# Two attention layers with a dense FFN and a top-2 expert FFN

A Trainium2 kernel in raw Bass, and a series of changes to it. Each change is traced through the code, then its result is given.

The kernel runs two attention layers, a dense FFN and a mixture of eight experts over 256 tokens, with one instruction stream per engine and semaphores between them. Weights stream through four-slot rings, `up_ring` and `dn_ring`; ACT and DVE split each piece into a high and a low part, and PE forms each product from three matmuls. The expert FFN is a loop of jobs of 96 token slots: `pick` builds a selection matrix, `gather` collects the tokens, and `result` copies the job's output into `m_y`. Pool saves each job but the last to `y_rows` and marks every save with an instruction on `tick` that raises `y_saved`. During the last job Pool gathers the saved rows back into `y_first` and `y_second`, DVE adds them to `h` with their weights, and PE scatters the last job's output straight from `m_y`.

## The inputs

The reference program's inputs, by name, type and shape:

~~~text
x: float32 [1, 256, 1024]
a_norm_w: float32 [1, 1024]
a_w_in: float32 [1, 1024, 2120]
a_q_norm_w: float32 [1, 128]
a_k_norm_w: float32 [1, 128]
a_w_out: float32 [1, 1024, 1024]
kv_norm_w: float32 [1024]
kv_w: float32 [1024, 2048]
b_norm_w: float32 [1, 1024]
b_w_q: float32 [1, 1024, 1024]
b_w_out: float32 [1, 1024, 1024]
ffn_norm_w: float32 [2, 1024]
dense_w_gate_up: float32 [1, 1024, 5632]
dense_w_down: float32 [1, 2816, 1024]
moe_router_w: float32 [1, 1024, 8]
moe_w_gate_up: float32 [1, 8, 1024, 5632]
moe_w_down: float32 [1, 8, 2816, 1024]
~~~

## The kernel

This version passes the check below. Parts that the changes do not touch are left out, as marked.

~~~python
import concourse.bass as bass
from concourse import mybir
from concourse.alu_op_type import AluOpType as ALU
from contextlib import ExitStack
P = 128
TOK = 256
NT = TOK // P
DM = 1024
KD = DM // P
HD = 128
NH = 8
NKV = 2
GROUP = NH // NKV
IH, ID = 8, 64
A_IN = 2120
C_K, C_V, C_QI, C_KI, C_WI = 1024, 1280, 1536, 2048, 2112
TOPK = 64
F = 2816
FSTEP = 256
STEPS = F // FSTEP
NEXP = 8
SLOTS = 96
CHUNKS = -(-TOK // SLOTS)
JOBS = NEXP * CHUNKS
RING = 4
EPS = 1e-6
SCALE = HD ** -0.5
NOT_CAUSAL = -1.0e38
TAKEN = -2.0e38
MASKED = -1.0e30
NO_SLOT = -1.0e4
K_ID, K_BEFORE, K_AFTER, K_ONES, K_IMASK, K_SLOT, K_COS, K_SIN = 0, 128, 256, 384, 512, 768, 864, 896
K_EPS, K_ROW = 928, 929
K_END = 945
NORM_A, NORM_F0, NORM_F1, NORM_KV, NORM_B = range(5)
T_IN, T_OUT, T_DENSE = 0, 5, 7
T_BQ, T_BK, T_BV, T_BO = T_DENSE + STEPS, T_DENSE + STEPS + 2, T_DENSE + STEPS + 4, T_DENSE + STEPS + 6
T_MOE = T_BO + 2
GROUPS = (STEPS + 1) // 2
IN_COLS = [(C_QI, 512), (C_KI, 72), (C_K, 512), (0, 512), (512, 512)]
def program(nc, x, a_norm_w, a_w_in, a_q_norm_w, a_k_norm_w, a_w_out, kv_norm_w, kv_w, b_norm_w,
# ... lines 42 to 44 left out
    ACT = mybir.ActivationFunctionType
    AX = mybir.AxisListType
    ctx = ExitStack()
    with ctx:
        def sb(name, shape, dt=f32):
            return ctx.enter_context(nc.sbuf_tensor(name, shape, dt))
        def sem(name):
            return ctx.enter_context(nc.semaphore(name))
# ... lines 53 to 86 left out
        rows_i = sb("rows_i", [P, 2, NT], i32)
        tick = sb("tick", [1, 1])[:, :]
        y_rows = nc.dram_tensor("y_rows", (JOBS * SLOTS, DM), f32, kind="Internal").ap()
        ident, before, after = cst[:, K_ID:K_ID + P], cst[:, K_BEFORE:K_BEFORE + P], cst[:, K_AFTER:K_AFTER + P]
# ... lines 91 to 95 left out
        sin = cst[:, K_SIN:K_SIN + 32].rearrange("p (t f) -> p t f", t=NT)
        pj_rest = work[:, 0:NT * (A_IN - DM)].rearrange("p (t c) -> p t c", t=NT)
        def proj(c, cols):
            return u[:, :, c:c + cols] if c < DM else pj_rest[:, :, c - DM:c - DM + cols]
        scratch = dn_ring[:, :, :].rearrange("p s c -> p (s c)")
        at = [0]
        def take(n):
            at[0] += n
            assert at[0] <= RING * 2048
            return scratch[:, at[0] - n:at[0]]
# ... lines 106 to 123 left out
        def two_heads(v):
            return v.rearrange("p (h c) -> p h c", h=2)
# ... lines 126 to 137 left out
        route_T = work[0:NEXP, 0:TOK]
        m_y = q_flat[0:SLOTS, 0:DM]
        m_u = q_flat[:, DM:DM + KD * SLOTS]
        m_u_hi = uT_hi[:, :, :].rearrange("p k t -> p (k t)")[:, 0:KD * SLOTS]
        m_u_lo = uT_lo[:, :, :].rearrange("p k t -> p (k t)")[:, 0:KD * SLOTS]
        m_hT_hi = hid_hi[:, 0:4 * SLOTS].rearrange("p (f c) -> p f c", f=4)
        m_hT_lo = hid_lo[:, 0:4 * SLOTS].rearrange("p (f c) -> p f c", f=4)
        y_first = u
        y_second = up_ring[:, (T_MOE + 7) % RING, 0:NT * DM].rearrange("p (t c) -> p t c", t=NT)
        pair = [ctx.enter_context(nc.psum_tensor(f"pair{i}", [P, 1024], f32)) for i in range(4)]
        tile_bank = (0, 1, 7)
# ... lines 149 to 165 left out
        qk_T, qk_T_sb = sem("qk_T"), sem("qk_T_sb")
        logits_ps, rowmax_done, exp_done, prob_done = sem("logits_ps"), sem("rowmax_done"), sem("exp_done"), sem("prob_done")
        probT_ps, probT_sb = sem("probT_ps"), sem("probT_sb")
        o_ps, o_h, o_l = sem("o_ps"), sem("o_h"), sem("o_l")
        res_ps = sem("res_ps")
        dve_chain = sem("dve_chain")
        silu_done, hid_raw, hid_h, hid_l = sem("silu_done"), sem("hid_raw"), sem("hid_h"), sem("hid_l")
        bk_sb, bq_sb = sem("bk_sb"), sem("bq_sb")
        z_ps, z_log, keep_raw, keep_done = sem("z_ps"), sem("z_log"), sem("keep_raw"), sem("keep_done")
        after_ps, expo_done, stick_raw, stick_done = sem("after_ps"), sem("expo_done"), sem("stick_raw"), sem("stick_done")
        v_ps, v_sb = sem("v_ps"), sem("v_sb")
        routeT_ps, routeT_sb = sem("routeT_ps"), sem("routeT_sb")
        route_ps, route_top, route_exp, sel_done = sem("route_ps"), sem("route_top"), sem("route_exp"), sem("sel_done")
        rank_ps, jobs_known = sem("rank_ps"), sem("jobs_known")
        e_silu, e_raw, e_hT, e_hT_h, e_hT_l = sem("e_silu"), sem("e_raw"), sem("e_hT"), sem("e_hT_h"), sem("e_hT_l")
        e_y_act, e_y_dve = sem("e_y_act"), sem("e_y_dve")
        e_pick, e_pickT, e_pickT_sb = sem("e_pick"), sem("e_pickT"), sem("e_pickT_sb")
        e_gather, e_u, e_u_h, e_u_l = sem("e_gather"), sem("e_u"), sem("e_u_h"), sem("e_u_l")
        e_scatter, e_added, out_done = sem("e_scatter"), sem("e_added"), sem("out_done")
        y_out, y_saved, tick_done = sem("y_out"), sem("y_saved"), sem("tick_done")
        y_zero, y_cleared = sem("y_zero"), sem("y_cleared")
        y_in_first = [sem(f"y_in_first{t}") for t in range(NT)]
        y_in_second = [sem(f"y_in_second{t}") for t in range(NT)]
        row_step = sem("row_step")
        block = ctx.enter_context(nc.Block())
        def up_tile(n, cols=512):
            return up_ring[:, n % RING, 0:KD * cols].rearrange("p (k c) -> p k c", k=KD)
        def ffn_up(s):
            return up_ring[:, s, :].rearrange("p (k g c) -> p k g c", k=KD, g=2)
        def ffn_dn(s):
            return dn_ring[:, s, :].rearrange("p (b n) -> p b n", b=2)
        def up_arrived(n):
            return 16 * sum(2 if T_DENSE <= m < T_DENSE + STEPS else 1 for m in range(n % RING, n + 1, RING))
        def dn_arrived(n):
            return 16 * (n // RING + 1)
        def job_arrived(first, i, k, before_jobs, transfers):
            slot = [(first + j) % RING for j in range(STEPS)]
            return k * (16 * transfers * slot.count(slot[i])) + (before_jobs + 16 * transfers * slot[:i + 1].count(slot[i]))
        def job_up_arrived(i, k):
            last = max(n for n in range(T_MOE) if n % RING == (T_MOE + i) % RING)
            return job_arrived(T_MOE, i, k, up_arrived(last), 2)
        def job_dn_arrived(i, k):
            last = max(n for n in range(STEPS) if n % RING == (STEPS + i) % RING)
            return job_arrived(STEPS, i, k, dn_arrived(last), 1)
        def job_free(first, i, k):
            last_user = i - RING if i >= RING else max(range(i, STEPS, RING)) - STEPS
            return k * (2 * STEPS) + 2 * (first + last_user + 1)
        FIRST = 3
        DN_LATE = 2
        def tile_cols(i):
            return 512 if i % STEPS < STEPS - 1 else FSTEP
        def hidden_blocks(g):
            return 4 if g % GROUPS < GROUPS - 1 else 2
        def silu_group(i):
            if i == STEPS + 1:
                return GROUPS
            return i // 2 if i % 2 and i <= STEPS else None
        def hidden_group(i):
            if i == STEPS + 2:
                return GROUPS
            return i // 2 - 1 if i % 2 == 0 and 2 <= i <= STEPS + 1 else None
        def job_piece(first, i, p, k):
            return k * (2 * STEPS) + (2 * (first + i) + p)
        def buffer(ring, n, cols):
            return ring[:, n % 2, 0:cols]
        def raw_piece(n, cols=512):
            return up_ring[:, (n // 2) % RING, 4 * cols * (n % 2):4 * cols * (n % 2 + 1)]
        def piece_cols(n):
            return IN_COLS[n // 2][1] if n < 2 * T_OUT else 512
        @block.sync
        def _(sp):
# ... lines 237 to 256 left out
            for i in range(STEPS + DN_LATE):
# ... lines 258 to 268 left out
                if m >= 0:
                    sp.dma_start(ffn_dn(m % RING), ddn[:, 2 * m:2 * m + 2, :]).then_inc(dn_in[m % RING], 16)
            for first, w, c0 in ((T_BQ, b_w_q[0], 0), (T_BK, kv_w, 0), (T_BV, kv_w, DM), (T_BO, b_w_out[0], 0)):
                for j in range(2):
                    columns(first + j, w, c0 + 512 * j)
            eup = moe_w_gate_up[0].rearrange("e (k p) (g c) -> e p k g c", p=P, g=2)
            edn = moe_w_down[0].rearrange("e (b p) n -> e p b n", p=P)
            def expert_up(i, e):
                s = (T_MOE + i) % RING
                if i < STEPS - 1:
                    c = 512 * (i // 2)
                    for part in range(2):
                        src = eup[bass.ds(e, 1), :, 4 * part:4 * part + 4, i % 2, c:c + 512]
                        sp.dma_start(up_tile(T_MOE + i)[:, 4 * part:4 * part + 4, :], src.rearrange("e p k c -> (e p) k c"))\
                          .then_inc(up_in[s], 16)
                else:
                    for g in range(2):
                        src = eup[bass.ds(e, 1), :, :, g, FSTEP * i:FSTEP * (i + 1)]
                        sp.dma_start(ffn_up(s)[:, :, g, :], src.rearrange("e p k c -> (e p) k c")).then_inc(up_in[s], 16)
            def expert_dn(i, e):
                s = (STEPS + i) % RING
                src = edn[bass.ds(e, 1), :, 2 * i:2 * i + 2, :]
                sp.dma_start(ffn_dn(s), src.rearrange("e p b n -> (e p) b n")).then_inc(dn_in[s], 16)
# ... lines 292 to 300 left out
            def job(k, e, next_e, last=False):
                for i in range(RING, STEPS + RING):
                    if i < STEPS or not last:
                        sp.wait_ge(up_l, job_free(T_MOE, i % STEPS, k + i // STEPS))
                        expert_up(i % STEPS, e if i < STEPS else next_e)
                    m = i - DN_LATE
                    if m < STEPS or not last:
                        sp.wait_ge(dn_l, job_free(STEPS, m % STEPS, k + m // STEPS))
                        expert_dn(m % STEPS, e if m < STEPS else next_e)
# ... lines 310 to 326 left out
        def _(pe):
# ... lines 328 to 341 left out
            def product(ps, a_hi, a_lo, b_hi, b_lo, start, stop, shared=False):
                pe.matmul(ps, a_hi, b_hi, start=start, stop=False, skip_group_check=shared)
                pe.matmul(ps, a_hi, b_lo, start=False, stop=False, skip_group_check=shared)
                return pe.matmul(ps, a_lo, b_hi, start=False, stop=stop, skip_group_check=shared)
# ... lines 346 to 423 left out
            for i in range(NH):
                mm = pe.matmul(pair[1][:, P * i:P * i + P], q_T[:, i, 0:P], kT_a[:, i // GROUP, 0:P],
                               start=True, stop=True)
            mm.then_inc(logits_ps, 1)
            for i in range(NH):
                mm = pe.matmul(pair[2 + i // 4][:, TOK * (i % 4):TOK * (i % 4) + TOK], q_T[:, i, P:TOK],
                               kT_a[:, i // GROUP, :], start=True, stop=True)
                if i % 4 == 3:
                    mm.then_inc(logits_ps, 1)
            for g in range(3):
                pe.wait_ge(prob_done, g + 1)
# ... lines 435 to 559 left out
            def gather(j):
                pe.wait_ge(e_pick, j + 1)
                for b in range(KD):
                    for t in range(NT):
                        c = SLOTS * (b % 4)
                        mm = pe.matmul(bank[4 + b // 4][:, c:c + SLOTS], u[:, t, P * b:P * b + P], m_pick[:, t, :],
                                       start=(t == 0), stop=(t == NT - 1))
                mm.then_inc(e_gather, 1)
            def tile_free(k, i):
                tile = i % STEPS
# ... lines 570 to 578 left out
            def expert_up(k, i, p):
                pe.wait_ge(up_l, job_piece(T_MOE, i, p + 1, k))
                if i % STEPS == 0 and p == 0:
                    pe.wait_ge(e_u_l, k + (i // STEPS + 1))
                if i >= 3 and p == 0:
                    tile_free(k, i)
                hi, lo = (buffer(b, p, 2048).rearrange("p (k c) -> p k c", k=4) for b in (up_hi, up_lo))
                for j in range(4):
                    c = slice(SLOTS * (4 * p + j), SLOTS * (4 * p + j + 1))
                    mm = product(bank[tile_bank[i % STEPS % 3]][0:SLOTS, :], m_u_hi[:, c], m_u_lo[:, c],
                                 hi[:, j, :], lo[:, j, :], p == 0 and j == 0, p == 1 and j == 3)
                mm.then_inc(up_used, 1)
# ... lines 591 to 598 left out
            def expert_dn(k, i):
                for f in range(2):
# ... lines 601 to 604 left out
                        pe.wait_ge(e_y_act, k + (i // STEPS + 1))
                        pe.wait_ge(e_y_dve, k + (i // STEPS + 1))
                    block_f = 2 * (i % STEPS % 2) + f
                    for half in range(2):
                        c = slice(512 * half, 512 * half + 512)
                        mm = product(pair[1][0:SLOTS, c], m_hT_hi[:, block_f, :], m_hT_lo[:, block_f, :],
                                     buffer(dn_hi, f, DM)[:, c], buffer(dn_lo, f, DM)[:, c],
                                     i % STEPS == 0 and f == 0, i % STEPS == STEPS - 1 and f == 1)
                    mm.then_inc(dn_used, 1)
            def iteration(k, i, last=False):
                up, g = i < STEPS or not last, hidden_group(i)
                if up:
                    expert_up(k, i, 0)
                if g is not None and (g < GROUPS or not last):
                    hidden_T(k, g)
                if up:
                    expert_up(k, i, 1)
                if i == 6 and last:
                    pe.wait_ge(e_pick, k + 1)
                    pe.wait_ge(e_u, k + 1)
                    for t in range(NT):
                        mm = pe.transpose(bank[5][0:SLOTS, P * t:P * t + P], m_pick[:, t, :], ident)
                    mm.then_inc(e_pickT, 1)
                if i == 8 and not last:
                    pe.wait_ge(e_u, k + 1)
                    gather(k + 1)
                if i >= DN_LATE and (i - DN_LATE < STEPS or not last):
                    expert_dn(k, i - DN_LATE)
            def job(k, last=False):
                for i in range(FIRST, STEPS + FIRST):
                    iteration(k, i, last)
            gather(0)
            for i in range(FIRST):
                iteration(0, i)
            with pe.Fori(0, NEXP - 1) as k:
                job(k)
            pe.wait_ge(jobs_known, 1)
            last_job = pe.value_load(n_last_job[0:1, 0:1], min_val=NEXP - 1, max_val=JOBS - 1)
            with pe.If(last_job > NEXP - 1):
                with pe.Fori(NEXP - 1, JOBS - 1) as k:
                    job(k)
            job(last_job, last=True)
            pe.wait_ge(e_pickT_sb, 1)
            for half in range(2):
                pe.wait_ge((e_y_act, e_y_dve)[half], last_job + 2)
                c = slice(512 * half, 512 * half + 512)
                pe.matmul(pair[2][:, c], m_pickT[:, 0:P], m_y[:, c], start=True, stop=True).then_inc(e_scatter, 1)
            for half in range(2):
                c = slice(512 * half, 512 * half + 512)
                pe.matmul(pair[0][:, c], m_pickT[:, P:TOK], m_y[:, c], start=True, stop=True).then_inc(e_scatter, 1)
        @block.scalar
        def _(act):
            for r, w in ((NORM_A, a_norm_w), (NORM_F0, ffn_norm_w), (NORM_KV, kv_norm_w.unsqueeze(0))):
                n = KD * w.shape[0]
                act.dma_start(norm_rows[KD * r:KD * r + n, :], w.rearrange("l (k c) -> (l k) c", c=P)).then_inc(rows_in, 16)
# ... lines 660 to 662 left out
            def copy(out_, in_, scale=1.0):
                return act.activation(out_, in_, ACT.Copy, scale=scale)
            def up_piece(n):
                if n == 0:
                    act.wait_ge(first_in, 16)
                elif n % 2 == 0 or n == 1:
                    act.wait_ge(up_in[(n // 2) % RING], up_arrived(n // 2))
                if n >= 2:
                    act.wait_ge(up_used, n - 1)
                cols = piece_cols(n)
                copy(buffer(up_hi, n, 4 * cols), raw_piece(n, cols)).then_inc(up_h, 1)
            def dn_piece(n):
                if n % 2 == 0:
                    act.wait_ge(dn_in[(n // 2) % RING], dn_arrived(n // 2))
                if n >= 2:
                    act.wait_ge(dn_used, n - 1)
                copy(buffer(dn_hi, n, DM), ffn_dn((n // 2) % RING)[:, n % 2, :]).then_inc(dn_h, 1)
            def squares(n):
                if n > 0:
                    act.activation(one_out[:, :], ones[0:1, 0:1], ACT.Sqrt)
                for half in range(2):
                    for t in range(NT):
# ... lines 685 to 688 left out
                        c = slice(512 * half, 512 * half + 512)
                        act.activation(u[:, t, c], h[:, t, c], ACT.Square, scale=DM ** -0.5,
                                       accum_out=mean_sq[:, n, t, half:half + 1]).then_inc(sumsq, 1)
                if n > 0:
                    roots(n)
            def roots(n):
                for t in range(NT):
                    act.wait_ge(ms_done, NT * n + t + 1)
                    act.activation(rs[:, n, t:t + 1], rs[:, n, t:t + 1], ACT.Sqrt).then_inc(root_done, 1)
            def uT_part(ready, norm):
                for b in range(4):
                    act.wait_ge(uT_ps, ready + b + 1)
                    for k in (2 * b, 2 * b + 1):
                        c = 256 * (k % 2)
                        e = copy(uT_hi[:, k, :], bank[4 + b][:, c:c + TOK], nw[:, KD * norm + k:KD * norm + k + 1])
                    e.then_inc(uT_h, 1)
            def output_part(n, ps):
                act.wait_ge(o_ps, n + 1)
                copy(uT_hi[:, 4 * (n % 2):4 * (n % 2) + 4, :], pair[ps][:, :].rearrange("p (i t) -> p i t", i=4)).then_inc(o_h, 1)
# ... lines 708 to 723 left out
            def heads(g):
                c, n = ((C_K, 2), (0, 4), (512, 4))[g]
                return [(t, i, proj(c, HD * n)[:, t, HD * i:HD * i + HD]) for t in range(NT) for i in range(n)]
# ... lines 727 to 834 left out
            def both_banks(ps):
                return ps[:, :].rearrange("p (h c) -> p h c", h=2)[:, :, 0:384]
# ... lines 837 to 846 left out
            def stick_weights(j):
                act.wait_ge(expo_done, j + 1)
                act.activation(att[:, 2 * j:2 * j + 2, :], neg[j % 2], ACT.Exp).then_inc(stick_raw, 1)
# ... lines 850 to 889 left out
            def gathered(k):
                act.wait_ge(e_u, k + 1)
                act.wait_ge(up_used, job_piece(T_MOE, 0, 0, k))
                copy(m_u_hi, m_u).then_inc(e_u_h, 1)
            def dn_step(k, i):
                for p in range(2):
                    if p == 0:
                        act.wait_ge(dn_in[(STEPS + i % STEPS) % RING], job_dn_arrived(i % STEPS, k + i // STEPS))
                    act.wait_ge(dn_used, job_piece(STEPS, i, p - 1, k))
                    copy(buffer(dn_hi, p, DM), ffn_dn((STEPS + i % STEPS) % RING)[:, p, :]).then_inc(dn_h, 1)
            def silu_step(k, g):
                act.wait_ge(up_used, job_piece(T_MOE, STEPS * (g // GROUPS) + 2 * (g % GROUPS), 2, k))
# ... lines 902 to 908 left out
            def result(k):
                act.wait_ge(dn_used, job_piece(STEPS, STEPS, 0, k))
                act.wait_ge(y_saved, k + 1)
                copy(m_y[:, 0:512], bank[2][0:SLOTS, :]).then_inc(e_y_act, 1)
            def iteration(k, i, last=False):
                for p in range(2):
                    if i < STEPS or not last:
                        up_half(k, i, p)
                    if i == STEPS and p == 0 and not last:
                        gathered(k + 1)
                if i == STEPS + 2:
                    result(k)
                g = silu_group(i)
                if g is not None and (g < GROUPS or not last):
                    silu_step(k, g)
                if i >= DN_LATE and (i - DN_LATE < STEPS or not last):
                    dn_step(k, i - DN_LATE)
                g = hidden_group(i)
                if g is not None and (g < GROUPS or not last):
                    hidden_step(k, g)
                if i == 7 and last:
                    act.wait_ge(e_pickT, 1)
                    copy(m_pickT, bank[5][0:SLOTS, 0:TOK]).then_inc(e_pickT_sb, 1)
            def job(k, last=False):
                act.activation(one_out[:, :], ones[0:1, 0:1], ACT.Silu)
                for i in range(FIRST, STEPS + FIRST):
                    iteration(k, i, last)
# ... lines 936 to 940 left out
            act.wait_ge(jobs_known, 1)
            last_job = act.value_load(n_last_job[0:1, 0:1], min_val=NEXP - 1, max_val=JOBS - 1)
            with act.If(last_job > NEXP - 1):
                with act.Fori(NEXP - 1, JOBS - 1) as k:
                    job(k)
            job(last_job, last=True)
        @block.gpsimd
        def _(pool):
            mask = before.unsqueeze(1).unsqueeze(1).to_broadcast([P, 2, 2, P])
            def diagonal(v):
                return v.rearrange("p h (b c) -> p h b c", b=3)[:, :, 0:3:2, :]
            def mask_keep(j):
                pool.wait_ge(keep_raw, j + 1)
                pool.tensor_tensor(diagonal(lk[j % 2]), diagonal(lk[j % 2]), mask, ALU.mult).then_inc(keep_done, 1)
            def mask_stick(j):
                pool.wait_ge(stick_raw, j + 1)
                v = diagonal(att[:, 2 * j:2 * j + 2, :])
                pool.tensor_tensor(v, v, mask, ALU.mult).then_inc(stick_done, 1)
            pool.wait_ge(consts_in, 16)
            pool.wait_ge(logits_ps, 3)
            pool.memset(m_y, 0.0).then_inc(y_zero, 1)
            pool.wait_ge(y_zero, 1)
            pool.dma_start(y_rows[(NEXP - 1) * SLOTS:, :].rearrange("(j s) c -> s j c", s=SLOTS),
                           m_y.unsqueeze(1).to_broadcast([SLOTS, JOBS - NEXP + 1, DM])).then_inc(y_cleared, 16)
            mask_keep(0)
            mask_keep(1)
            mask_stick(0)
            mask_keep(2)
            mask_stick(1)
            mask_keep(3)
            mask_stick(2)
            mask_stick(3)
            steps = [0]
            def then_next(ins):
                steps[0] += 1
                ins.then_inc(row_step, 1)
                pool.wait_ge(row_step, steps[0])
            def folded(v):
                for n in (4, 2, 1):
                    then_next(pool.tensor_tensor(v[:, :, 0:n], v[:, :, 0:n], v[:, :, n:2 * n], ALU.add))
                return v[:, :, 0:1]
            pool.memset(tick, 0.0).then_inc(y_saved, 1)
            pool.wait_ge(jobs_known, 1)
            rank, routed, gate, misc = rt[:, 3], rt[:, 5], rt[:, 7], rt[:, 9]
# ... lines 985 to 992 left out
            then_next(pool.tensor_tensor(first_row, row, spare, ALU.mult))
            then_next(pool.tensor_tensor(second_row, row, second, ALU.mult))
            then_next(pool.tensor_tensor(gate1, gate, spare, ALU.mult))
            then_next(pool.tensor_tensor(gate2, gate, second, ALU.mult))
            first_row, second_row, gate1, gate2 = (folded(v) for v in (first_row, second_row, gate1, gate2))
            then_next(pool.tensor_scalar(spare[:, 0, 0:1], misc[:, 0, 6:7], float(SLOTS), float((NEXP - 1) * SLOTS) - NO_SLOT,
                                         ALU.mult, ALU.add))
            then_next(pool.tensor_scalar(kept[:, :, 0:1], second_row, spare[:, 0, 0:1], None, ALU.is_lt))
            then_next(pool.tensor_tensor(gate2, gate2, kept[:, :, 0:1], ALU.mult))
            then_next(pool.tensor_tensor(second_row, second_row, first_row, ALU.subtract))
            then_next(pool.tensor_tensor(second_row, second_row, kept[:, :, 0:1], ALU.mult))
            then_next(pool.tensor_tensor(second_row, second_row, first_row, ALU.add))
            then_next(pool.tensor_scalar(rows_i[:, 0, :].unsqueeze(2), first_row, NO_SLOT, None, ALU.add))
            then_next(pool.tensor_scalar(rows_i[:, 1, :].unsqueeze(2), second_row, NO_SLOT, None, ALU.add))
            def save(k):
                pool.wait_ge(e_y_act, k + 2)
                pool.wait_ge(e_y_dve, k + 2)
                pool.dma_start(y_rows[bass.ds(k * SLOTS, SLOTS), :], m_y).then_inc(y_out, 16)
                pool.wait_ge(y_saved, k + 1)
                pool.wait_ge(y_out, 16 * k + 16)
                pool.tensor_tensor(tick, tick, tick, ALU.mult).then_inc(y_saved, 1)
            with pool.Fori(0, NEXP - 1) as k:
                save(k)
            last_job = pool.value_load(n_last_job[0:1, 0:1], min_val=NEXP - 1, max_val=JOBS - 1)
            with pool.If(last_job > NEXP - 1):
                with pool.Fori(NEXP - 1, JOBS - 1) as k:
                    save(k)
            pool.wait_ge(y_saved, last_job + 1)
            pool.wait_ge(e_gather, last_job + 1)
            pool.tensor_tensor(tick, tick, tick, ALU.mult).then_inc(tick_done, 1)
            for t in range(NT):
                pool.indirect_dma_start(y_first[:, t, :], None, y_rows, bass.IndirectOffsetOnAxis(rows_i[:, 0, t:t + 1], 0))\
                    .then_inc(y_in_first[t], 16)
            pool.wait_ge(up_l, job_piece(T_MOE, 7, 2, last_job))
            pool.wait_ge(tick_done, 1)
            pool.tensor_tensor(tick, tick, tick, ALU.mult)
            for t in range(NT):
                pool.indirect_dma_start(y_second[:, t, :], None, y_rows, bass.IndirectOffsetOnAxis(rows_i[:, 1, t:t + 1], 0))\
                    .then_inc(y_in_second[t], 16)
        @block.vector
        def _(dve):
            marks = [0]
            def mark(ins):
                marks[0] += 1
                ins.then_inc(dve_chain, 1)
                return marks[0]
            def reads(n):
                dve.wait_ge(dve_chain, n)
            def rstd(n, t):
                dve.wait_ge(sumsq, 4 * n + NT + t + 1)
                dve.scalar_tensor_tensor(rs[:, n, t:t + 1], mean_sq[:, n, t, 0:1], EPS, mean_sq[:, n, t, 1:2], ALU.add, ALU.add)\
                   .then_inc(ms_done, 1)
                dve.wait_ge(root_done, NT * n + t + 1)
# ... lines 1046 to 1050 left out
            def up_piece(n):
                cols = piece_cols(n)
                dve.wait_ge(up_h, n + 1)
                dve.tensor_tensor(buffer(up_lo, n, 4 * cols), raw_piece(n, cols), buffer(up_hi, n, 4 * cols).bitcast(f32),
                                  ALU.subtract).then_inc(up_l, 1)
            def dn_piece(n):
                dve.wait_ge(dn_h, n + 1)
                dve.tensor_tensor(buffer(dn_lo, n, DM), ffn_dn((n // 2) % RING)[:, n % 2, :],
                                  buffer(dn_hi, n, DM).bitcast(f32), ALU.subtract).then_inc(dn_l, 1)
            def uT_part(m, norm):
                for b in range(4):
                    dve.wait_ge(uT_h, 4 * m + b + 1)
                    for k in (2 * b, 2 * b + 1):
                        c = 256 * (k % 2)
                        last = dve.scalar_tensor_tensor(uT_lo[:, k, :], bank[4 + b][:, c:c + TOK],
                                                        nw[:, KD * norm + k:KD * norm + k + 1],
                                                        uT_hi[:, k, :].bitcast(f32), ALU.mult, ALU.subtract)
                    last.then_inc(uT_l, 1)
# ... lines 1069 to 1082 left out
            def rope(v, half, step):
                n = v.shape[2]
                shape = [P, NT, n, half]
                c = cos[:, :, 0:16:step].unsqueeze(2).to_broadcast(shape)
                s = sin[:, :, 0:16:step].unsqueeze(2).to_broadcast(shape)
                tmp = rope_tmp
                t1, t2, t3, t4 = (tmp[:, 256 * j:256 * j + NT * n * half].rearrange("p (t n f) -> p t n f", t=NT, n=n)
# ... lines 1090 to 1109 left out
            for t in range(NT):
                dve.tensor_copy(ki2[:, t, :].rearrange("p (r d) -> p r d", r=2),
                                proj(C_KI, ID)[:, t, :].unsqueeze(1).to_broadcast([P, 2, ID]))
            dve.tensor_scalar(w_idx[:, :, :], proj(C_WI, IH), IH ** -0.5, None, ALU.mult).then_inc(idx_roped, 1)
            up_piece(6)
# ... lines 1115 to 1119 left out
            def qk_rotate(g):
                c, n = ((C_K, 2), (0, 4), (512, 4))[g]
                v = proj(c, HD * n).rearrange("p t (n d) -> p t n d", d=HD)
                if g < 2:
                    w = qk_w[:, int(g == 0), :].unsqueeze(1).unsqueeze(1).to_broadcast([P, NT, n, HD])
                    dve.wait_ge(qk_scaled, g + 1)
                    last = dve.tensor_tensor(v, v, w, ALU.mult)
# ... lines 1127 to 1174 left out
            def group(g):
                return (prob0, 0, 8, 0) if g == 0 else (prob1[:, 4 * (g - 1):4 * g, :], 4 + 4 * g, 4, 1)
            for g in range(3):
                prob, r, n, t = group(g)
                dve.wait_ge(logits_ps, g + 1)
                reads(done[t])
                for b in range(2):
                    part = prob[:, b * n // 2:(b + 1) * n // 2, :]
                    last = dve.scalar_tensor_tensor(part, bank[2 * (g + 1) + b].rearrange("p (i s) -> p i s", i=n // 2), SCALE,
                                                    bias[t].unsqueeze(1).to_broadcast([P, n // 2, P * (t + 1)]),
                                                    ALU.mult, ALU.add)
                reads(mark(last))
                dve.tensor_reduce(soft[:, 0, r:r + n], prob, AX.X, ALU.max, negate=True).then_inc(rowmax_done, 1)
            for g in range(3):
                prob, r, n, t = group(g)
                dve.wait_ge(exp_done, g + 1)
                reads(mark(dve.reciprocal(soft[:, 2, r:r + n], soft[:, 1, r:r + n])))
                dve.tensor_tensor(prob, prob, soft[:, 2, r:r + n].unsqueeze(2).to_broadcast([P, n, P * (t + 1)]),
                                  ALU.mult).then_inc(prob_done, 1)
            output_part(0, 3)
# ... lines 1195 to 1213 left out
                dve.wait_ge(hid_raw, i + 1)
                dve.wait_ge(hid_h, i + 1)
                dve.tensor_tensor(d_lo, d_raw[:, i % 2], d_hi.bitcast(f32), ALU.subtract).then_inc(hid_l, 1)
                dn_piece(2 * i + 1)
            dve.wait_ge(dn_used, 2 * STEPS)
            for half in range(2):
                for t in range(NT):
                    c = slice(512 * half, 512 * half + 512)
                    dve.tensor_tensor(h[:, t, c], h[:, t, c], bank[4 + 2 * t + half], ALU.add).then_inc(h_done, 1)
            dve.wait_ge(h_done, 8)
            normalise(2)
            n = 2 * T_BQ
            up_piece(n)
            uT_part(2, NORM_B)
            for m in range(1, 5):
                up_piece(n + m)
            uT_part(3, NORM_KV)
            up_piece(n + 5)
            dve.wait_ge(y_cleared, 16)
            for j in range(2):
                dve.wait_ge(up_used, 2 * (T_BQ + j + 1))
                dve.tensor_copy(q_T[:, 4 * j:4 * j + 4, :], pair[j][:, :].rearrange("p (i t) -> p i t", i=4)).then_inc(bq_sb, 1)
            for m in range(6, 10):
                up_piece(n + m)
            def both_banks(ps):
                return ps[:, :].rearrange("p (h c) -> p h c", h=2)[:, :, 0:384]
            def log_keep(j):
                z, b = both_banks(pair[j % 2]), j % 2
                dve.wait_ge(z_ps, j + 1)
                dve.wait_ge(z_log, 3 * j + 3)
                reads(mark(dve.tensor_scalar(lb[b], z, SCALE, 0.0, ALU.mult, ALU.min)))
                reads(mark(dve.tensor_tensor(lb[b], lb[b], absz[b], ALU.subtract)))
                if j >= 2:
                    dve.wait_ge(after_ps, j - 1)
                dve.scalar_tensor_tensor(lk[b], z, -SCALE, lb[b], ALU.mult, ALU.add).then_inc(keep_raw, 1)
            def exponent(j):
                dve.wait_ge(after_ps, j + 1)
                dve.tensor_tensor(neg[j % 2], both_banks(pair[2]), lb[j % 2], ALU.add).then_inc(expo_done, 1)
# ... lines 1252 to 1268 left out
            def up_half(k, i, p):
                dve.wait_ge(up_h, job_piece(T_MOE, i, p + 1, k))
                dve.tensor_tensor(buffer(up_lo, p, 2048), raw_piece(2 * (T_MOE + i % STEPS) + p),
                                  buffer(up_hi, p, 2048).bitcast(f32), ALU.subtract).then_inc(up_l, 1)
            dve.memset(m_y[:, 0:512], 0.0).then_inc(e_y_act, 1)
            dve.memset(m_y[:, 512:1024], 0.0).then_inc(e_y_dve, 1)
            dve.memset(slot_of[:, :, JOBS:JOBS + 1], NO_SLOT)
            dve.memset(gate_of[:, :, 0:1], 0.0)
            uT_part(4, NORM_F1)
# ... lines 1278 to 1294 left out
            dve.tensor_tensor(misc[:, :, 0:1], first, second, ALU.is_gt)
            dve.tensor_tensor(gt, lg, second.to_broadcast(wide), ALU.is_gt)
            reads(mark(dve.tensor_tensor(eq, lg, second.to_broadcast(wide), ALU.is_equal)))
            for t in range(NT):
                dve.tensor_tensor_scan(rank[:, t, :], ones[:, 0:NEXP], eq[:, t, :], 0.0, ALU.mult, ALU.add)
            reads(mark(dve.tensor_scalar(misc[:, :, 1:2], misc[:, :, 0:1], -1.0, 2.0, ALU.mult, ALU.add)))
            reads(mark(dve.tensor_tensor(fits, rank, misc[:, :, 1:2].to_broadcast(wide), ALU.is_le)))
            reads(mark(dve.tensor_tensor(fits, fits, eq, ALU.mult)))
            dve.tensor_tensor(routed, fits, gt, ALU.add).then_inc(sel_done, 1)
# ... lines 1304 to 1307 left out
            reads(mark(dve.reciprocal(misc[:, :, 4:5], misc[:, :, 3:4])))
            reads(mark(dve.tensor_tensor(gate, ex, misc[:, :, 4:5].to_broadcast(wide), ALU.mult)))
            dve.wait_ge(rank_ps, 1)
            ranks = bank[0][:, 0:NT * NEXP].rearrange("p (t e) -> p t e", t=NT)
            reads(mark(dve.tensor_scalar(rank, ranks, -NO_SLOT, None, ALU.add)))
            reads(mark(dve.tensor_tensor(rank, rank, routed, ALU.mult)))
            def pick(j):
                for t in range(NT):
                    last = dve.tensor_scalar(m_pick[:, t, :], slot_no, slot_of[:, t, bass.ds(j, 1)], None, ALU.is_equal)
                last.then_inc(e_pick, 1)
            slots = [dve.tensor_scalar(slot_of[:, :, NEXP * c:NEXP * (c + 1)], rank, NO_SLOT - SLOTS * c, None, ALU.add)
                     for c in range(CHUNKS)]
            reads(mark(slots[-1]))
            pick(0)
            for c in range(CHUNKS):
                dve.tensor_copy(gate_of[:, :, 1 + NEXP * c:1 + NEXP * (c + 1)], gate)
            reads(mark(dve.tensor_reduce(misc[:, 0, 5:6], bank[0][:, 2 * NEXP:3 * NEXP], AX.X, ALU.max)))
            reads(mark(dve.tensor_scalar(misc[:, 0, 6:7], misc[:, 0, 5:6], float(SLOTS), float(JOBS - NEXP),
                                         ALU.is_gt, ALU.mult)))
            for t in range(NT):
                dve.tensor_tensor_scan(rows_f[:, 1, t, :], ones[:, 0:NEXP], routed[:, t, :], 0.0, ALU.mult, ALU.add)
            dve.tensor_scalar(n_last_job[:, :], misc[:, 0, 6:7], float(NEXP - 1), None, ALU.add).then_inc(jobs_known, 1)
            def gathered(k):
                dve.wait_ge(e_gather, k + 1)
                w = nw[:, KD * NORM_F1:KD * (NORM_F1 + 1)].rearrange("p (b j) -> p b j", b=2).unsqueeze(3)\
                    .to_broadcast([P, 2, 4, SLOTS])
                src = pair[2][:, :].rearrange("p (b c) -> p b c", b=2)[:, :, 0:4 * SLOTS].rearrange("p b (j c) -> p b j c", j=4)
                dve.tensor_tensor(m_u.rearrange("p (b j c) -> p b j c", b=2, j=4), src, w, ALU.mult).then_inc(e_u, 1)
            def gathered_lo(k):
                dve.wait_ge(e_u, k + 1)
                dve.wait_ge(e_u_h, k + 1)
                dve.tensor_tensor(m_u_lo, m_u, m_u_hi.bitcast(f32), ALU.subtract).then_inc(e_u_l, 1)
            def add_saved(rows_in, rows, which, t):
                dve.wait_ge(rows_in[t], 16)
                dve.scalar_tensor_tensor(h[:, t, :], rows[:, t, :], rows_f[:, which, t, 0:1], h[:, t, :], ALU.mult, ALU.add)
# ... lines 1343 to 1348 left out
            def dn_step(k, i):
                for p in range(2):
                    dve.wait_ge(dn_h, job_piece(STEPS, i, p + 1, k))
                    dve.tensor_tensor(buffer(dn_lo, p, DM), ffn_dn((STEPS + i % STEPS) % RING)[:, p, :],
                                      buffer(dn_hi, p, DM).bitcast(f32), ALU.subtract).then_inc(dn_l, 1)
            def multiply_step(k, g):
                tile = STEPS * (g // GROUPS) + 2 * (g % GROUPS)
# ... lines 1356 to 1364 left out
            def hidden_lo(k, g):
                dve.wait_ge(e_hT_h, k * GROUPS + (g + 1))
                n = hidden_blocks(g)
                dve.tensor_tensor(m_hT_lo[:, 0:n, :], bank[6][:, 0:n * SLOTS].rearrange("p (f c) -> p f c", f=n),
                                  m_hT_hi[:, 0:n, :].bitcast(f32), ALU.subtract).then_inc(e_hT_l, 1)
            def result(k):
                dve.wait_ge(dn_used, job_piece(STEPS, STEPS, 0, k))
                dve.wait_ge(y_saved, k + 1)
                dve.tensor_copy(m_y[:, 512:1024], bank[3][0:SLOTS, :]).then_inc(e_y_dve, 1)
            def iteration(k, i, last=False):
                g = hidden_group(i)
                for p in range(2):
                    if i < STEPS or not last:
                        up_half(k, i, p)
                    if i == STEPS and p == 0 and not last:
                        gathered_lo(k + 1)
                    if g is not None and p == 0 and g != GROUPS - 1 and (g < GROUPS or not last):
                        multiply_step(k, g)
                if i == STEPS:
                    multiply_step(k, GROUPS - 1)
                if i == STEPS + 2:
                    result(k)
                if i >= DN_LATE and (i - DN_LATE < STEPS or not last):
                    dn_step(k, i - DN_LATE)
                if g is not None and (g < GROUPS or not last):
                    hidden_lo(k, g)
                if i == 7 and not last:
                    dve.wait_ge(e_gather, k + 1)
                    pick(k + 1)
                if i == 9 and not last:
                    gathered(k + 1)
                if last and i in (7, 8):
                    add_saved(y_in_first, y_first, 4, i - 7)
                if last and i in (10, 11):
                    add_saved(y_in_second, y_second, 5, i - 10)
            def job(k, last=False):
                for i in range(FIRST, STEPS + FIRST):
                    iteration(k, i, last)
            dve.wait_ge(jobs_known, 1)
            up_half(0, 0, 0)
            up_half(0, 0, 1)
            gathered(0)
            gathered_lo(0)
            for i in range(1, FIRST):
                iteration(0, i)
            with dve.Fori(0, NEXP - 1) as k:
                job(k)
            last_job = dve.value_load(n_last_job[0:1, 0:1], min_val=NEXP - 1, max_val=JOBS - 1)
            with dve.If(last_job > NEXP - 1):
                with dve.Fori(NEXP - 1, JOBS - 1) as k:
                    job(k)
            job(last_job, last=True)
            add_scattered(last_job, 0)
            add_scattered(last_job, 1)
def shape_constants():
    import numpy as np
# ... lines 1421 to 1429 left out
    c[:, K_ROW:K_ROW + NT * NEXP] = SLOTS * np.tile(np.arange(NEXP), NT)
# ... lines 1431 to 1435 left out
_INS = ["x", "a_norm_w", "a_w_in", "a_q_norm_w", "a_k_norm_w", "a_w_out", "kv_norm_w", "kv_w", "b_norm_w",
        "b_w_q", "b_w_out", "ffn_norm_w", "dense_w_gate_up", "dense_w_down", "moe_router_w",
        "moe_w_gate_up", "moe_w_down"]
def kernel(**inputs):
# ... lines 1440 to 1445 left out
    args = [nc.dram_tensor(name, a.shape, mybir.dt.from_np(a.dtype), kind="ExternalInput").ap()
            for name, a in arrays.items()]
    args.append(nc.dram_tensor("out_0", (1, TOK, DM), mybir.dt.float32, kind="ExternalOutput").ap())
# ... lines 1449 to 1451 left out
~~~

## The check

Each version is built for the chip and then run in the instruction-level simulator with its race detector on. The run must end, and the outputs must be finite and agree with the reference within bounds. A version can fail by a data race (a PSUM bank conflict among them), a semaphore race, a deadlock, NaN or inf, wrong values, a read of memory that it has not written, or a refusal by the build. The simulator fills memory that was never written with NaN and refuses most reads of bytes that still belong to an earlier tile.

## Change 1, to the kernel above

~~~diff
--- before.py
+++ after.py
@@ -1017,9 +1017,10 @@
             with pool.If(last_job > NEXP - 1):
                 with pool.Fori(NEXP - 1, JOBS - 1) as k:
                     save(k)
-            pool.wait_ge(y_saved, last_job + 1)
             pool.wait_ge(e_gather, last_job + 1)
-            pool.tensor_tensor(tick, tick, tick, ALU.mult).then_inc(tick_done, 1)
+            pool.tensor_tensor(tick, tick, tick, ALU.mult).then_inc(y_saved, 1)
+            pool.wait_ge(y_saved, last_job + 2)
+            pool.tensor_tensor(tick, tick, tick, ALU.mult)
             for t in range(NT):
                 pool.indirect_dma_start(y_first[:, t, :], None, y_rows, bass.IndirectOffsetOnAxis(rows_i[:, 0, t:t + 1], 0))\
                     .then_inc(y_in_first[t], 16)
@@ -1388,6 +1389,9 @@
                     dn_step(k, i - DN_LATE)
                 if g is not None and (g < GROUPS or not last):
                     hidden_lo(k, g)
+                if i == 5 and last:
+                    dve.wait_ge(e_gather, k + 1)
+                    pick(k)
                 if i == 7 and not last:
                     dve.wait_ge(e_gather, k + 1)
                     pick(k + 1)
~~~

The change has the Pool engine's post-save `tick` instruction increment `y_saved` instead of `tick_done`, waits for `last_job + 2`, and repeats `pick(k)` in the last job. Two things are to be checked: whether the transposes of `m_pick` on PE start only after the repeated `pick(k)` has finished, and whether every remaining wait on `tick_done` has an increment that can satisfy it.

The repeated `pick(k)` ends DVE's step 5, ahead of `up_half(k, 6, 1)` on the same queue. PE's `expert_up(k, 6, 1)`, before the transposes, waits for `up_l` at `job_piece(T_MOE, 6, 2, k)` = 22k + 66, which that `up_half` supplies. VectorE's queue is strict FIFO, so the transposes follow the repeated `pick(k)`.

`tick_done` has lost its one increment, while `pool.wait_ge(tick_done, 1)` still stands before the gathers into `y_second`. Pool would park there at 0, but an earlier line breaks first.

The memset and `last_job` saves bring `y_saved` to `last_job + 1`; inside the final save Pool waited only for `last_job`. The next `tick` instruction now stands behind `e_gather` alone. `gather(last_job)` runs at step 8 of job `last_job - 1`, while the final save needs that job's `result` at step 13, so `e_gather` does not cover it. `tick` is read with the final save's write of it unordered, which is a data race.

Verdict: it fails with a data race.

Result: the version failed with a data race.

~~~text
RaceCondition: Single-core race (core 0)
READ(tick) without proper synchronization with prior op WRITE(tick) which is Pool instruction #62, but this READ is only synchronized with Pool instructions through #60.
Prior Instruction I-7195 :  PL TensorTensor wait:S[y_out]>=R[Pool_tmp_7192] out=[dt.float32@tick_set:[[1, 1], [1, 1]]] in=[dt.float32@tick_set:[[1, 1], [1, 1]], dt.float32@tick_set:[[1, 1], [1, 1]]] op=AluOpType.mult  update:S[y_saved]++1
Current Instruction I-7241 :  PL TensorTensor wait:S[e_gather]>=R[Pool_tmp_7237] out=[dt.float32@tick_set:[[1, 1], [1, 1]]] in=[dt.float32@tick_set:[[1, 1], [1, 1]], dt.float32@tick_set:[[1, 1], [1, 1]]] op=AluOpType.mult  update:S[y_saved]++1
~~~

## Change 2, to the kernel above

~~~diff
--- before.py
+++ after.py
@@ -1024,7 +1024,6 @@
                 pool.indirect_dma_start(y_first[:, t, :], None, y_rows, bass.IndirectOffsetOnAxis(rows_i[:, 0, t:t + 1], 0))\
                     .then_inc(y_in_first[t], 16)
             pool.wait_ge(up_l, job_piece(T_MOE, 7, 2, last_job))
-            pool.wait_ge(tick_done, 1)
             pool.tensor_tensor(tick, tick, tick, ALU.mult)
             for t in range(NT):
                 pool.indirect_dma_start(y_second[:, t, :], None, y_rows, bass.IndirectOffsetOnAxis(rows_i[:, 1, t:t + 1], 0))\
~~~

The change removes the Pool engine's wait on `tick_done` before the last `tensor_tensor` on `tick` and the gathers into `y_second`. Two things are to be checked: whether that `tensor_tensor` is ordered after the earlier one that writes `tick` and increments `tick_done`, and whether the gathers into `y_second` start only after all reads of the `up_ring` slot it overlays.

The post-save `tensor_tensor` writes `tick` and raises `tick_done` to 1. The next instruction on `tick` has one wait in front of it, for `up_l` at `job_piece(T_MOE, 7, 2, last_job)`, 22 * last_job + 68, which DVE's `up_half(last_job, 7, 1)` supplies. DVE waits for `y_in_first` only in `add_saved`, first at the end of step 7, after that `up_half`. So the count can stand while the write of `tick` is in flight, and no wait of Pool covers that write. The read of `tick` is a data race.

By the Trainium skill's GPSIMD page a Q7 core takes its next instruction once its own share is done. `tick` has one partition, so one core serves both, and the hazard that page names, a read of what a different core wrote, does not arise; the detector's rule is broken all the same.

`y_second` overlays slot (26 + 7) % 4 = 1. Tiles 3 and 7 use it in the last job, and `up_half(last_job, 7, 1)` reads it last. Its `up_l` still gates these gathers.

Verdict: it fails with a data race.

Result: the version failed with a data race.

~~~text
RaceCondition: Single-core race (core 0)
READ(tick) without proper synchronization with prior op WRITE(tick) which is Pool instruction #63, but this READ is only synchronized with Pool instructions through #62.
Prior Instruction I-7242 :  PL TensorTensor wait:S[e_gather]>=R[Pool_tmp_7237] out=[dt.float32@tick_set:[[1, 1], [1, 1]]] in=[dt.float32@tick_set:[[1, 1], [1, 1]], dt.float32@tick_set:[[1, 1], [1, 1]]] op=AluOpType.mult  update:S[tick_done]++1
Current Instruction I-7254 :  PL TensorTensor wait:S[up_l]>=R[Pool_tmp_7251] out=[dt.float32@tick_set:[[1, 1], [1, 1]]] in=[dt.float32@tick_set:[[1, 1], [1, 1]], dt.float32@tick_set:[[1, 1], [1, 1]]] op=AluOpType.mult 
~~~

## Change 3, to the kernel above

~~~diff
--- before.py
+++ after.py
@@ -183,7 +183,6 @@
         e_gather, e_u, e_u_h, e_u_l = sem("e_gather"), sem("e_u"), sem("e_u_h"), sem("e_u_l")
         e_scatter, e_added, out_done = sem("e_scatter"), sem("e_added"), sem("out_done")
         y_out, y_saved, tick_done = sem("y_out"), sem("y_saved"), sem("tick_done")
-        y_zero, y_cleared = sem("y_zero"), sem("y_cleared")
         y_in_first = [sem(f"y_in_first{t}") for t in range(NT)]
         y_in_second = [sem(f"y_in_second{t}") for t in range(NT)]
         row_step = sem("row_step")
@@ -620,7 +619,7 @@
                 if up:
                     expert_up(k, i, 1)
                 if i == 6 and last:
-                    pe.wait_ge(e_pick, k + 1)
+                    pe.wait_ge(e_pick, k + 2)
                     pe.wait_ge(e_u, k + 1)
                     for t in range(NT):
                         mm = pe.transpose(bank[5][0:SLOTS, P * t:P * t + P], m_pick[:, t, :], ident)
@@ -957,11 +956,6 @@
                 v = diagonal(att[:, 2 * j:2 * j + 2, :])
                 pool.tensor_tensor(v, v, mask, ALU.mult).then_inc(stick_done, 1)
             pool.wait_ge(consts_in, 16)
-            pool.wait_ge(logits_ps, 3)
-            pool.memset(m_y, 0.0).then_inc(y_zero, 1)
-            pool.wait_ge(y_zero, 1)
-            pool.dma_start(y_rows[(NEXP - 1) * SLOTS:, :].rearrange("(j s) c -> s j c", s=SLOTS),
-                           m_y.unsqueeze(1).to_broadcast([SLOTS, JOBS - NEXP + 1, DM])).then_inc(y_cleared, 16)
             mask_keep(0)
             mask_keep(1)
             mask_stick(0)
@@ -1008,7 +1002,6 @@
                 pool.wait_ge(e_y_act, k + 2)
                 pool.wait_ge(e_y_dve, k + 2)
                 pool.dma_start(y_rows[bass.ds(k * SLOTS, SLOTS), :], m_y).then_inc(y_out, 16)
-                pool.wait_ge(y_saved, k + 1)
                 pool.wait_ge(y_out, 16 * k + 16)
                 pool.tensor_tensor(tick, tick, tick, ALU.mult).then_inc(y_saved, 1)
             with pool.Fori(0, NEXP - 1) as k:
@@ -1229,7 +1222,6 @@
                 up_piece(n + m)
             uT_part(3, NORM_KV)
             up_piece(n + 5)
-            dve.wait_ge(y_cleared, 16)
             for j in range(2):
                 dve.wait_ge(up_used, 2 * (T_BQ + j + 1))
                 dve.tensor_copy(q_T[:, 4 * j:4 * j + 4, :], pair[j][:, :].rearrange("p (i t) -> p i t", i=4)).then_inc(bq_sb, 1)
@@ -1388,6 +1380,9 @@
                     dn_step(k, i - DN_LATE)
                 if g is not None and (g < GROUPS or not last):
                     hidden_lo(k, g)
+                if i == 5 and last:
+                    dve.wait_ge(e_gather, k + 1)
+                    pick(k)
                 if i == 7 and not last:
                     dve.wait_ge(e_gather, k + 1)
                     pick(k + 1)
~~~

The change drops the zeroing of the tail of `y_rows` and the `y_saved` wait in `save`, repeats `pick(k)` in the last job, and raises the `e_pick` threshold before the transposes. Two things are to be checked: whether every row of `y_rows` named by `rows_i` is written by a `save` before its gather, and whether each `tensor_tensor` in `save` follows the completed previous write of `tick`.

`save(k)` fills rows 96k to 96k + 95 and waits for `y_out` at 16k + 16 before it raises `y_saved`. The gathers follow a wait for `last_job + 1`: the memset plus all saves. `last_job` is 7, or 23 when an expert has over 96 tokens. Where `second_row` is not below 96 * last_job, `kept` puts `first_row` in its place. `slot_of` gives expert e, chunk c the job 8c + e, so the last job is expert 7's alone. The scan counts routed experts upward from 0, so expert 7 can only be second. Every named row lies in a saved job.

Before the `tensor_tensor` of `save(k)`, Pool waits for `e_y_act` and `e_y_dve` at k + 2. DVE's memsets give 1, so `result(k)` gives the last, after waiting for `y_saved` at k + 1: the memset and k saves, complete.

The repeated `pick(k)` makes `e_pick` `last_job + 2`. It precedes `up_half(k, 6, 1)`, whose `up_l` PE needs before the raised wait, so that wait is met.

Verdict: it passes the check.

Result: the version passed the check.

## Change 4, on top of change 3

~~~diff
--- before.py
+++ after.py
@@ -182,7 +182,7 @@
         e_pick, e_pickT, e_pickT_sb = sem("e_pick"), sem("e_pickT"), sem("e_pickT_sb")
         e_gather, e_u, e_u_h, e_u_l = sem("e_gather"), sem("e_u"), sem("e_u_h"), sem("e_u_l")
         e_scatter, e_added, out_done = sem("e_scatter"), sem("e_added"), sem("out_done")
-        y_out, y_saved, tick_done = sem("y_out"), sem("y_saved"), sem("tick_done")
+        y_out, y_saved = sem("y_out"), sem("y_saved")
         y_in_first = [sem(f"y_in_first{t}") for t in range(NT)]
         y_in_second = [sem(f"y_in_second{t}") for t in range(NT)]
         row_step = sem("row_step")
@@ -1010,14 +1010,14 @@
             with pool.If(last_job > NEXP - 1):
                 with pool.Fori(NEXP - 1, JOBS - 1) as k:
                     save(k)
-            pool.wait_ge(y_saved, last_job + 1)
             pool.wait_ge(e_gather, last_job + 1)
-            pool.tensor_tensor(tick, tick, tick, ALU.mult).then_inc(tick_done, 1)
+            pool.tensor_tensor(tick, tick, tick, ALU.mult).then_inc(y_saved, 1)
+            pool.wait_ge(y_saved, last_job + 2)
+            pool.tensor_tensor(tick, tick, tick, ALU.mult)
             for t in range(NT):
                 pool.indirect_dma_start(y_first[:, t, :], None, y_rows, bass.IndirectOffsetOnAxis(rows_i[:, 0, t:t + 1], 0))\
                     .then_inc(y_in_first[t], 16)
             pool.wait_ge(up_l, job_piece(T_MOE, 7, 2, last_job))
-            pool.wait_ge(tick_done, 1)
             pool.tensor_tensor(tick, tick, tick, ALU.mult)
             for t in range(NT):
                 pool.indirect_dma_start(y_second[:, t, :], None, y_rows, bass.IndirectOffsetOnAxis(rows_i[:, 1, t:t + 1], 0))\
~~~

The change removes `tick_done`, lets the Pool engine's post-save `tick` instruction increment `y_saved`, and waits for `last_job + 2` before a further `tick` instruction and the gathers. Two things are to be checked: whether the gathers into `y_first` start only after all saves and all PE reads of `u`, and whether each `tensor_tensor` on `tick` is ordered after the previous write of `tick`.

The memset raises `y_saved` to 1, the saves raise it to `last_job + 1`, and the first post-save `tick` instruction to `last_job + 2`. Each save waits for `y_out` at 16k + 16 before its increment. The instruction giving the last one waits for `e_gather` at `last_job + 1`, raised by the final matmul of `gather(last_job)`. The gathers into `y_first` therefore follow all saves and PE's reads of `u`.

The final save has k = last_job - 1. Its wait for `e_y_act` at k + 2 covers `result(k)`, hence `y_saved` at `last_job`, the previous save's write. Its own write is reported by `last_job + 1`, which Pool does not await before the first post-save instruction reads `tick`. `gather(last_job)` runs at step 8 of that job, `result` at step 13, so `e_gather` does not cover it. That read is a data race.

The instruction after the `up_l` wait also reads `tick` behind an unreported write, but Pool reaches it later. One Q7 core serves the single partition of `tick`, so no hazard between cores arises; the detector's rule is broken all the same.

Verdict: it fails with a data race.

Result: the version failed with a data race.

~~~text
RaceCondition: Single-core race (core 0)
READ(tick) without proper synchronization with prior op WRITE(tick) which is Pool instruction #60, but this READ is only synchronized with Pool instructions through #58.
Prior Instruction I-7188 :  PL TensorTensor wait:S[y_out]>=R[Pool_tmp_7185] out=[dt.float32@tick_set:[[1, 1], [1, 1]]] in=[dt.float32@tick_set:[[1, 1], [1, 1]], dt.float32@tick_set:[[1, 1], [1, 1]]] op=AluOpType.mult  update:S[y_saved]++1
Current Instruction I-7231 :  PL TensorTensor wait:S[e_gather]>=R[Pool_tmp_7227] out=[dt.float32@tick_set:[[1, 1], [1, 1]]] in=[dt.float32@tick_set:[[1, 1], [1, 1]], dt.float32@tick_set:[[1, 1], [1, 1]]] op=AluOpType.mult  update:S[y_saved]++1
~~~

## Change 5, to the kernel above

~~~diff
--- before.py
+++ after.py
@@ -620,7 +620,7 @@
                 if up:
                     expert_up(k, i, 1)
                 if i == 6 and last:
-                    pe.wait_ge(e_pick, k + 1)
+                    pe.wait_ge(e_pick, k + 2)
                     pe.wait_ge(e_u, k + 1)
                     for t in range(NT):
                         mm = pe.transpose(bank[5][0:SLOTS, P * t:P * t + P], m_pick[:, t, :], ident)
@@ -1388,6 +1388,9 @@
                     dn_step(k, i - DN_LATE)
                 if g is not None and (g < GROUPS or not last):
                     hidden_lo(k, g)
+                if i == 5 and last:
+                    dve.wait_ge(e_gather, k + 1)
+                    pick(k)
                 if i == 7 and not last:
                     dve.wait_ge(e_gather, k + 1)
                     pick(k + 1)
~~~

The change repeats `pick(k)` at step 5 of the last job and makes PE wait for `e_pick` to reach `k + 2` before it transposes `m_pick`. Two things are to be checked: whether `e_pick` reaches `last_job + 2` without DVE waiting on PE work behind that wait, and whether the repeated `pick(k)` overwrites `m_pick` only after the last `gather` has read it.

`pick(0)`, the `pick(k + 1)` of each earlier job and the repeat raise `e_pick` to `last_job + 2`, 9 for a `last_job` of 7. At the repeat DVE waits for `e_gather` at k + 1, which PE raises at step 8 of the job before. DVE's `dn_step(k, 3)` in step 5 needs ACT's halves, which wait for `dn_used` at 22k + 27 and 22k + 28, from `expert_dn(k, 2)` in PE's step 4. PE passes `expert_up(k, 6, 1)` before the raised wait, and that needs `up_l` at 22k + 66 from `up_half(k, 6, 1)`, queued behind the repeat. The count stands when PE arrives, so no circle closes.

`gather(j)` puts its `e_gather` increment on its final matmul. The Trainium skill's TensorE page states that matmuls complete in program order, so `last_job + 1` means `gather(last_job)` has read all of `m_pick`. The repeat then writes it from the same column of `slot_of`, and the transposes follow at k + 2.

Verdict: it passes the check.

Result: the version passed the check.

## Change 6, on top of change 5

~~~diff
--- before.py
+++ after.py
@@ -620,7 +620,7 @@
                 if up:
                     expert_up(k, i, 1)
                 if i == 6 and last:
-                    pe.wait_ge(e_pick, k + 2)
+                    pe.wait_ge(e_pick, k + 1)
                     pe.wait_ge(e_u, k + 1)
                     for t in range(NT):
                         mm = pe.transpose(bank[5][0:SLOTS, P * t:P * t + P], m_pick[:, t, :], ident)
~~~

The change lowers the `e_pick` threshold that PE waits for before transposing `m_pick` in the last job from `k + 2` to `k + 1`. Two things are to be checked: whether the repeated `pick(k)` writes `m_pick` only after the last `gather` has read it, and whether the waits PE has passed by then order the transposes after that `pick(k)`.

The repeated `pick(k)` waits for `e_gather` at k + 1, with k equal to `last_job`. `gather(j)` raises that count once, on its final matmul, so `last_job + 1` is the increment of `gather(last_job)`, made at step 8 of the job before. Matmuls complete in program order, so its reads of `m_pick` are over when DVE writes.

`e_pick` stands at `last_job + 1` from the picks of earlier jobs, so the lowered wait can pass without the repeat. PE has passed another wait by then. `expert_up(k, 6, 1)` precedes the transposes and needs `up_l` at `job_piece(T_MOE, 6, 2, k)`, 22k + 2 * 32 + 2 = 22k + 66.

DVE's `up_half(k, 6, 1)` supplies that count, in the step after the one that ends with `pick(k)`. The Trainium skill's PSUM page states that VectorE's queue is strict FIFO and that an increment on an engine instruction fires at its completion. Both `tensor_scalar` writes of the repeat are therefore complete, and `pe.transpose` reads a finished `m_pick`.

Verdict: it passes the check.

Result: the version passed the check.

## Change 7, to the kernel above

~~~diff
--- before.py
+++ after.py
@@ -1008,7 +1008,6 @@
                 pool.wait_ge(e_y_act, k + 2)
                 pool.wait_ge(e_y_dve, k + 2)
                 pool.dma_start(y_rows[bass.ds(k * SLOTS, SLOTS), :], m_y).then_inc(y_out, 16)
-                pool.wait_ge(y_saved, k + 1)
                 pool.wait_ge(y_out, 16 * k + 16)
                 pool.tensor_tensor(tick, tick, tick, ALU.mult).then_inc(y_saved, 1)
             with pool.Fori(0, NEXP - 1) as k:
~~~

The change removes the Pool engine's wait for `y_saved` to reach `k + 1` from `save`, leaving its waits on `e_y_act`, `e_y_dve` and `y_out`. Two things are to be checked: whether the previous write of `tick` is complete, by the waits that remain, before each `tensor_tensor` in `save`, and whether `result` overwrites `m_y` only after the preceding transfer to `y_rows` has finished.

`pool.memset(tick, 0.0)` raises `y_saved` to 1 and `save(j)` raises it to j + 2, so a count of k + 1 reports the write of `tick` just before that of `save(k)`. DVE's memsets of `m_y` set `e_y_act` and `e_y_dve` to 1, and `result(k)` raises each to k + 2, ACT for one half and DVE for the other. Both `result` functions wait for `y_saved` at k + 1 before they copy. `save(k)` waits for both counts at k + 2, so the previous write of `tick` is complete before its `tensor_tensor`. For k = 0 that write is the memset.

`result(k)` overwrites `m_y` after `y_saved` reaches k + 1. For k above 0 that is the increment of `save(k - 1)`, made after `y_out` reached 16k. Each transfer adds 16, and `save(k)` issues its own only after `result(k)`. One save is in flight at a time, so 16k means that the preceding transfer has landed whole and no longer reads `m_y`.

Verdict: it passes the check.

Result: the version passed the check.
